# A change to a kernel

A Trainium2 kernel in Tile for eight cores. Each change is traced through the code before it is run; then its result is given, and at the end why.

## The inputs

From the reference program:

~~~python
D_MODEL = 2048
BATCH = 1
SEQ = 256
DEPTH = 1
PLE_DIM = 256
HGRN_HEADS = 8
HGRN_HEAD_DIM = 128
HGRN_WIDTH = HGRN_HEADS * HGRN_HEAD_DIM
HGRN_CHUNK = 64
MOBA_HEADS = 8
MOBA_HEAD_DIM = 128
MOBA_WIDTH = MOBA_HEADS * MOBA_HEAD_DIM
MOBA_BLOCK = 256
MOBA_TOPK = 3
MOBA_QBLOCK = 64
ROPE_THETA = 10000.0
N_GROUPS = 4
EXPERTS_PER_GROUP = 8
N_EXPERTS = N_GROUPS * EXPERTS_PER_GROUP
TOPK_IN_GROUP = 2
D_EXPERT = 512
MOE_ROW_BLOCK = 128
IN_COLS = 4 * HGRN_WIDTH + 3 * MOBA_WIDTH + 2 * D_MODEL
EPS = 1e-6
NEG_INF = -1e30
kernel_name = "hybrid_hgrn2_moba_hmoe_block"
_drawn_inputs = setup_float32
def setup_float32(seed: int = 0) -> dict:
    key = jax.random.key(0)
    ks = jax.random.split(key, 20)
    f32 = jnp.float32
    nrm = lambda k, shape, s: jax.random.normal(k, shape, f32) * s
    gain = lambda k, shape: 1.0 + 0.02 * jax.random.normal(k, shape, f32)
    return {
        "x": nrm(ks[0], (BATCH, SEQ, D_MODEL), 1.0),
        "p": nrm(ks[1], (DEPTH, BATCH, SEQ, PLE_DIM), 1.0),
        "norm_mix_g": gain(ks[2], (DEPTH, D_MODEL)),
        "w_in": nrm(ks[3], (DEPTH, D_MODEL, IN_COLS), D_MODEL ** -0.5),
        "hgrn_lb_raw": nrm(ks[4], (DEPTH + 1, HGRN_WIDTH), 0.5),
        "hgrn_norm_g": gain(ks[5], (DEPTH, HGRN_HEAD_DIM)),
        "w_up_hgrn": nrm(ks[6], (DEPTH, HGRN_WIDTH, D_MODEL), HGRN_WIDTH ** -0.5),
        "w_up_moba": nrm(ks[7], (DEPTH, MOBA_WIDTH, D_MODEL), MOBA_WIDTH ** -0.5),
        "w_out": nrm(ks[8], (DEPTH, D_MODEL, D_MODEL), D_MODEL ** -0.5),
        "norm_ffn_g": gain(ks[9], (DEPTH, D_MODEL)),
        "w_router_group": nrm(ks[10], (DEPTH, D_MODEL, N_GROUPS), D_MODEL ** -0.5),
        "w_router_expert": nrm(ks[11], (DEPTH, D_MODEL, N_EXPERTS), D_MODEL ** -0.5),
        "w_exp_gate": nrm(ks[12], (DEPTH, N_EXPERTS, D_MODEL, D_EXPERT), D_MODEL ** -0.5),
        "w_exp_up": nrm(ks[13], (DEPTH, N_EXPERTS, D_MODEL, D_EXPERT), D_MODEL ** -0.5),
        "w_exp_down": nrm(ks[14], (DEPTH, N_EXPERTS, D_EXPERT, D_MODEL), D_EXPERT ** -0.5),
        "norm_ple_g": gain(ks[15], (DEPTH, D_MODEL)),
        "w_ple_gate": nrm(ks[16], (DEPTH, D_MODEL, D_MODEL), D_MODEL ** -0.5),
        "w_ple_proj": nrm(ks[17], (DEPTH, PLE_DIM, D_MODEL), PLE_DIM ** -0.5),
        "norm_final_g": gain(ks[18], (D_MODEL,)),
    }
def setup_float32(seed=0):
    import zlib
    import numpy as np
    out = dict(_drawn_inputs(seed))
    spreads = {}
    factors = {'hgrn_norm_g': 3.319, 'norm_ple_g': 49.601, 'norm_final_g': 8.09, 'norm_ffn_g': 2.817}
    for name, (base, spread) in spreads.items():
        noise = np.random.default_rng([zlib.crc32(name.encode()), seed]).standard_normal(out[name].shape)
        drawn = base * np.exp(spread * noise) if base else spread * noise
        out[name] = __import__('jax').numpy.asarray(drawn.astype(out[name].dtype))
    for name, factor in factors.items():
        out[name] = (out[name] * factor).astype(out[name].dtype)
    return out
def setup_inputs():
    return {k: jnp.asarray(v).astype(jnp.bfloat16) for k, v in setup_float32(0).items()}
~~~

## The kernel

This version passes the check below. Parts that the changes do not touch are left out, as marked.

~~~python
import numpy as np
import ml_dtypes
from contextlib import ExitStack
import concourse.bass as bass
import concourse.tile as tile
from concourse import mybir
from concourse.libnrt import PhysicalAddress, get_dma_mask_from_physical, logical_to_physical_core_id
BF = mybir.dt.bfloat16
H16 = mybir.dt.float16
F32 = mybir.dt.float32
U8 = mybir.dt.uint8
I32 = mybir.dt.int32
A = mybir.ActivationFunctionType
O = mybir.AluOpType
AX = mybir.AxisListType
ET = mybir.EngineType
ALL8 = ("core_a", "core_b", "hbm")
GROUPS = [list(range(8))]
EPS = 1e-6
D = 2048
NLE = "natural_log_exp_and_others"
EXPSET = "exp_and_others"
def input_shard_spec():
    return {
        "hgrn_lb_raw": (None, ALL8),
# ... lines 26 to 39 left out
def _constants():
# ... lines 41 to 44 left out
    rot = np.zeros((128, 128))
    rot[p[:64] + 64, p[:64]] = -1.0
    rot[p[64:] - 64, p[64:]] = 1.0
    tri = (p[:, None] < p[None, :]).astype(np.float32)
    iota = np.tile(np.arange(32)[None, :], (128, 1))
    ehot = (p[:, None] // 32 == np.arange(4)[None, :]).astype(np.float32)
    b = np.concatenate([np.eye(128), tri, rot, iota, ehot], 1).astype(np.float32)
    m = [(p[:, None] == p[None, :])]
    for l in range(7):
        h = 1 << l
# ... lines 55 to 57 left out
def kernel(tc, ins, outs):
# ... lines 59 to 63 left out
    pid = nc.partition_id()
    V, S, G, T, SP = nc.vector, nc.scalar, nc.gpsimd, nc.tensor, nc.sync
    w_in = ins["w_in"][0]
    with ExitStack() as ctx:
# ... lines 68 to 71 left out
        def ps(shape, dt=F32):
            return pp.tile(shape, dt, name="ps", tag="ps")
        def sb(name, shape, dt=F32, tag=None, bufs=None):
            if tag is None:
                return mp.tile(shape, dt, name=name)
            return mp.tile(shape, dt, name=name, tag=tag, bufs=bufs or 1)
        def tmp(name, shape=(128, 256), dt=F32):
            return mp.tile(list(shape), dt, name=name, tag="t1", bufs=8)
        def big(name, tag, dt, pat, **kw):
            n = 4160 if dt in (BF, H16) else 2080
            t = mp.tile([128, n], dt, name=name, tag=tag)
            return t[:, 0:n - n // 65].rearrange(pat, **kw)
        dmas = []
        def wload(srcs, shape, sub=None, into=None):
            t = wp.tile([128] + shape, BF, name="w", tag="w") if into is None else into
            dsts = [t[:]] if sub is None else sub(t)
            for d_, s_ in zip(dsts, srcs):
                i_ = SP.dma_start(out=d_, in_=s_)
                if len(dmas) >= 3:
                    tc.add_manual_dep(
                        i_.ins, dmas[-3].ins.name,
                        mybir.DependencyInfo(mybir.DependencyClass.Sync, mybir.DependencyReason.DATA),
                        reason="pace the weight stream",
                    )
                dmas.append(i_)
            return t
        def allgather(stream, send, recv, pat="R p f -> S p R f"):
            with tc.collective(replica_groups=GROUPS, shared_outs=[recv], sems=1, stream=stream) as cc:
                (r,) = cc.sems
                inc = cc.remote_dma_broadcast_einops(recv, send, remote_sem=r, repeat=pat)
                cc.wait_inc(r, inc, acquire=[recv])
        def to_rank0(stream, send, recv, a):
            with tc.collective(replica_groups=GROUPS, shared_outs=[recv[:, a]], sems=1, stream=stream) as cc:
                (r,) = cc.sems
                for arm in tc.SwitchCoreId([ET.Pool], n=256):
                    rank = arm.logical % 8
                    to = logical_to_physical_core_id(arm.logical - rank, arm.node_id_4, trn_type="TRN2")
                    pa, mask = PhysicalAddress.from_phys(to), get_dma_mask_from_physical(arm.pa.phys, to)
                    cc.remote_dma(recv[:, a, rank, :], send, remote_sem=r, pid=pa.pnc, routing_id=pa.rid, dma_engine_mask=mask)
                    if rank == 0:
                        n = 0
                        for k in range(8):
                            src = logical_to_physical_core_id(arm.logical + k, arm.node_id_4, trn_type="TRN2")
                            n += bin(get_dma_mask_from_physical(src, to)).count("1")
                        cc.wait_inc(r, n, acquire=[recv[:, a]])
        def kp(ap):
            return ap.rearrange("(k p) c -> p k c", p=128)
        def head_cols(base):
            return kp(w_in[:, bass.ds(pid * 128 + base, 128)])
        ctx.enter_context(tc.manual_schedule(engines={ET.PE, ET.Activation, ET.DVE, ET.SP}))
        cstb = sb("cstb", [128, 420], BF)
        S.dma_start(out=cstb[:], in_=cb_d[:, :])
        x_sb = big("x_sb", "B0", BF, "p (a d) -> p a d", a=2)
        xs = ins["x"][0].rearrange("(a p) d -> p a d", p=128)
        for a in range(2):
            SP.dma_start(out=x_sb[:, a, :], in_=xs[:, a, :])
        rows = sb("rows", [19, 128], BF)
        S.dma_start(out=rows[0:16, :], in_=ins["norm_mix_g"][0].rearrange("(k p) -> k p", p=128))
        SP.dma_start(out=rows[16:17, :], in_=ins["hgrn_norm_g"][:, :])
        SP.dma_start(out=rows[17:19, :], in_=ins["hgrn_lb_raw"][:, :])
        identb, trib, rotb = cstb[:, 0:128], cstb[:, 128:256], cstb[:, 256:384]
        iotab, ehot = cstb[:, 384:416], cstb[:, 416:420]
# ... lines 134 to 137 left out
        SP.dma_start(out=rows2[0:2, :], in_=ins["norm_ple_g"][0].rearrange("(k p) -> k p", p=128))
        SP.dma_start(out=rows2[2:4, :], in_=ins["norm_ffn_g"][0].rearrange("(k p) -> k p", p=128))
# ... lines 140 to 145 left out
        SP.dma_start(out=cstm[:], in_=cm_d[:, :].rearrange("p (l c) -> p l c", l=8))
        w_mk = wload([head_cols(5120)], [16, 128])
        trigf = sb("trigf", [128, 512], H16)
        SP.dma_start(out=trigf[:], in_=trig_d[:, :])
# ... lines 150 to 158 left out
        gfin_b = sb("gfin_b", [128, 256], BF)
        wr_b = sb("wr_b", [128, 2, 36], BF)
        grow = sb("grow", [1, 512], BF)
        SP.dma_start(out=grow[:, 0:256], in_=ins["norm_ffn_g"][:, :])
        SP.dma_start(out=grow[:, 256:512], in_=ins["norm_final_g"][:].rearrange("(a d) -> a d", a=1))
        SP.dma_start(out=wr_b[:, :, 0:4], in_=kp(ins["w_router_group"][0]))
        SP.dma_start(out=wr_b[:, :, 4:36], in_=kp(ins["w_router_expert"][0]))
        epsb = sb("epsb", [128, 1])
# ... lines 167 to 169 left out
        onesb = sb("onesb", [128, 128], BF)
        G.memset(onesb[:], 1.0)
        identf = sb("identf", [128, 128])
        G.tensor_copy(out=identf[:], in_=identb)
        identh = sb("identh", [128, 128], H16)
        G.tensor_copy(out=identh[:], in_=identb)
        causal = sb("causal", [128, 128])
        G.tensor_scalar(out=causal[:], in0=trib, scalar1=-1e30, scalar2=None, op0=O.mult)
# ... lines 178 to 182 left out
        S.activation(out=jk[0][:], in_=x_sb[:, 0, :], func=A.Square, accum_out=ss0[:, 0:1])
# ... lines 184 to 186 left out
        V.tensor_copy(out=par[:], in_=pr[:])
        g_mix, g_hn, lbr = par[:, 0:16], par[:, 16:17], par[:, 17:19]
        V.scalar_tensor_tensor(out=jk[1][:], in0=x_sb[:, 1, :], scalar=1.0, in1=x_sb[:, 1, :], op0=O.mult, op1=O.mult,
                               accum_out=ss0[:, 1:2])
# ... lines 191 to 203 left out
        V.tensor_sub(out=th[:], in0=lbr[:, 0:1], in1=lbr[:, 1:2])
        V.tensor_scalar(out=th[:], in0=th[:], scalar1=-80.0, scalar2=None, op0=O.max)
# ... lines 206 to 221 left out
        G.tensor_copy(out=xo[:], in_=x_sb[:, :, bass.ds(pid * 256, 256)])
        S.preload_act_table_set(EXPSET)
        lb = sb("lb", [128, 1])
        V.tensor_scalar(out=lb[:], in0=th[:], scalar1=1.0, scalar2=None, op0=O.add)
        V.reciprocal(out=lb[:], in_=lb[:])
        hA = sb("hA", [128, 1])
        V.tensor_scalar(out=hA[:], in0=lb[:], scalar1=-0.5, scalar2=0.5, op0=O.mult, op1=O.add)
        hB = sb("hB", [128, 1])
        V.tensor_scalar(out=hB[:], in0=lb[:], scalar1=0.5, scalar2=0.5, op0=O.mult, op1=O.add)
        gn = sb("gn", [128, 1])
        V.tensor_scalar(out=gn[:], in0=g_hn, scalar1=0.25, scalar2=None, op0=O.mult)
        def projT(w, two):
            p_ = ps([128, 256])
            for kt in range(16):
                T.matmul(p_[:], lhsT=w(kt), rhs=xh[:, kt, :], start=kt == 0, stop=kt == 15 and not two)
                if two:
                    T.matmul(p_[:], lhsT=w(kt), rhs=xl[:, kt, :], start=False, stop=kt == 15)
            return p_
        p_f = ps([128, 256])
        prb = ps([128, 256])
        for kt in range(16):
# ... lines 243 to 246 left out
        V.tensor_copy(out=rsB[:], in_=prb[:])
        cosR = sb("cosR", [128, 256], tag="cosR")
        sinR = sb("sinR", [128, 256])
        G.tensor_mul(out=cosR[:], in0=trigf[:, 0:256], in1=rsB[:])
        G.tensor_mul(out=sinR[:], in0=trigf[:, 256:512], in1=rsB[:])
        def gate_z(p_, name):
            z = tmp(name)
            V.tensor_mul(out=z[:], in0=p_[:], in1=rsB[:])
            return z
        def tanh_half(z, name, out=None):
            t_ = tmp(name) if out is None else out
            S.activation(out=t_[:] if out is None else out, in_=z[:], func=A.Tanh, scale=0.5)
            return t_
# ... lines 260 to 262 left out
        V.tensor_scalar(out=fg[:], in0=tf[:], scalar1=hA[:, 0:1], scalar2=hB[:, 0:1], op0=O.mult, op1=O.add)
        V.tensor_scalar(out=fg[:], in0=fg[:], scalar1=1e-19, scalar2=None, op0=O.max)
        kk_ = sb("kk", [128, 256], tag="kk")
        V.tensor_scalar(out=kk_[:], in0=fg[:], scalar1=-1.0, scalar2=1.0, op0=O.mult, op1=O.add)
        kk16 = sb("kk16", [128, 256], H16)
        G.tensor_copy(out=kk16[:], in_=kk_[:])
# ... lines 269 to 272 left out
        V.scalar_tensor_tensor(out=q2[:], in0=tq[:], scalar=1.0, in1=zq[:], op0=O.add, op1=O.mult)
        q16 = sb("q16", [128, 256], H16)
        G.tensor_copy(out=q16[:], in_=q2[:])
        S.preload_act_table_set(NLE)
        lf = tmp("lf")
        S.activation(out=lf[:], in_=fg[:], func=A.Ln)
        bb = sb("bb", [128, 256], tag="bb")
        V.tensor_tensor_scan(out=bb[:], data0=onesf[:], data1=lf[:], initial=0.0, op0=O.mult, op1=O.add)
# ... lines 281 to 310 left out
        V.scalar_tensor_tensor(out=og3[:], in0=tog[:], scalar=1.0, in1=zog[:], op0=O.add, op1=O.mult)
        V.tensor_scalar(out=og3[:], in0=og3[:], scalar1=gn[:, 0:1], scalar2=None, op0=O.mult)
        vh = sb("vh", [128, 2, 128], tag="vh")
        vm = sb("vm", [128, 2, 128], H16)
        for a in range(2):
            S.activation(out=vh[:, a, :], in_=p_v[:, a, 0:128], func=A.Copy, scale=rs[:, a:a + 1])
            S.activation(out=vm[:, a, :], in_=p_v[:, a, 128:256], func=A.Copy, scale=rs[:, a:a + 1])
        def level(l):
            p_s = ps([128, 2, 128])
            for i in range(2):
                sl = slice(i * 128, (i + 1) * 128)
                if l < 0:
                    T.matmul(p_s[:, i, :], lhsT=kk16[:, sl], rhs=q16[:, sl], start=True, stop=True)
                else:
                    T.matmul(p_s[:, i, :], lhsT=qk[:, l, sl], rhs=qk[:, l, sl], start=True, stop=True)
            V.copy_predicated(out=acc[:], mask=cstm[:, l + 1:l + 2, :].to_broadcast([128, 2, 128]), data=p_s[:])
        def rope_rot(p_, i):
            S.activation(out=kr[:, i, :], in_=p_[:], func=A.Copy)
            p_r = ps([128, 256])
            T.matmul(p_r[:], lhsT=rotb, rhs=kr[:, i, :], start=True, stop=True)
            return p_r
        def rope(p_, p_r, i):
            t_ = tmp("ra")
            V.tensor_mul(out=t_[:], in0=p_[:], in1=cosR[:])
            u_ = tmp("rb")
            V.tensor_mul(out=u_[:], in0=p_r[:], in1=sinR[:])
            V.tensor_add(out=kq[:, i, :], in0=t_[:], in1=u_[:])
# ... lines 338 to 347 left out
        S.activation(out=sc01[:], in_=p_s7[:], func=A.Copy)
# ... lines 349 to 354 left out
        S.activation(out=osq[:], in_=p_o[:], func=A.Square)
# ... lines 356 to 360 left out
        T.matmul(p_m[:], lhsT=onesf[:, 0:128], rhs=osq[:], start=True, stop=True)
        def gate_proj(nm, j, two):
            return projT(lambda kt: w_g[nm, kt // 8][:, kt % 8, j * 128:(j + 1) * 128], two)
        rso = tmp("rso")
        S.activation(out=rso[:], in_=p_m[:], func=A.Ln, scale=0.25 / 128.0, bias=epsb[:, 0:1])
        S.activation(out=rso[:], in_=rso[:], func=A.Exp, scale=-0.5)
        V.tensor_mul(out=rso[:], in0=rso[:], in1=og3[:])
        oh = tmp("oh")
        V.tensor_mul(out=oh[:], in0=p_o[:], in1=rso[:])
        def hilo(send, src):
            V.tensor_copy(out=send[:, 0:256], in_=src)
            V.tensor_sub(out=send[:, 256:512], in0=src, in1=send[:, 0:256])
        sndH = sb("sndH", [128, 512], H16)
# ... lines 374 to 376 left out
        scale = 128.0 ** -0.5
        P_ = [sb("P0", [128, 128], H16), sb("P1", [128, 256], H16)]
# ... lines 379 to 408 left out
        PT = sb("PT", [128, 3, 128], H16)
        V.tensor_copy(out=PT[:], in_=p_t[:])
# ... lines 411 to 417 left out
        V.tensor_copy(out=sndA[:], in_=p_om[:])
        allgather("e1a", sndA[:], evA[:])
        tanh_half(gate_z(p_gb0, "gz"), "", out=gt["b"][:, 0, :])
        def up_h(j):
            p_ = ps([128, 256])
            for r in range(8):
                for i in range(2):
                    T.matmul(p_[:], lhsT=w_uh[:, r, j * 128:(j + 1) * 128], rhs=evH[:, r, i * 256:(i + 1) * 256],
                             start=r == 0 and i == 0, stop=r == 7 and i == 1)
            return p_
        def gated(nm, j, p_):
            m_ = tmp("m" + nm)
            V.scalar_tensor_tensor(out=m_[:], in0=gt[nm][:, j, :], scalar=1.0, in1=p_[:], op0=O.add, op1=O.mult)
            return m_
        def up_m(j):
            p_ = ps([128, 256])
            for r in range(8):
                T.matmul(p_[:], lhsT=w_um[:, r, j * 128:(j + 1) * 128], rhs=evA[:, r, :], start=r == 0, stop=r == 7)
            return p_
        sndM = [sb("sndM%d" % j, [128, 512], H16) for j in range(2)]
        evM = []
        def merge(j, ma, p_):
            m_ = gated("b", j, p_)
            V.tensor_add(out=m_[:], in0=m_[:], in1=ma[:])
            hilo(sndM[j], m_[:])
            evM.append(big("evM%d" % j, "B%d" % j, H16, "p (r f) -> p r f", r=8))
            allgather("e2%d" % j, sndM[j][:], evM[j])
# ... lines 445 to 456 left out
        V.tensor_copy(out=par2[:], in_=pr2[:])
        g_ple, g_ffn = par2[:, 0:2], par2[:, 2:4]
        V.tensor_scalar(out=g_ple, in0=g_ple, scalar1=1.0 / 32.0, scalar2=None, op0=O.mult)
        p_gr = ps([128, 512])
        T.matmul(p_gr[:], lhsT=onesb[0:1, :], rhs=grow[:], start=True, stop=True)
        V.tensor_copy(out=gffn_b[:], in_=p_gr[:, 0:256])
        V.tensor_copy(out=gfin_b[:], in_=p_gr[:, 256:512])
        wr = sb("wr", [128, 2, 36])
        for j in range(2):
            V.tensor_scalar(out=wr[:, j, :], in0=wr_b[:, j, :], scalar1=g_ffn[:, j:j + 1], scalar2=None, op0=O.mult)
# ... lines 467 to 477 left out
        x1 = sb("x1", [128, 2, 256])
        x1T = sb("x1T", [128, 2, 256])
        x1g = sb("x1g", [128, 512], BF, tag="vh")
        jk2 = sb("jk2", [128, 256], BF)
# ... lines 482 to 500 left out
        V.tensor_reduce(out=lg[:].rearrange("p a f -> p (a f)"), in_=evL[:].rearrange("p r f -> p f r"), axis=AX.X, op=O.add)
        rs2 = sb("rs2", [128, 2, 1])
        S.activation(out=rs2[:], in_=lg[:, :, 36:37], func=A.Ln, scale=1.0 / D, bias=epsb[:, 0:1])
        S.activation(out=rs2[:], in_=rs2[:], func=A.Exp, scale=-0.5)
        gmx = sb("gmx", [128, 2, 1])
        V.reduce_max(out=gmx[:], in_=lg[:, :, 0:4], axis=AX.X)
        goh = sb("goh", [128, 2, 4])
        V.tensor_tensor(out=goh[:], in0=lg[:, :, 0:4], in1=gmx[:].to_broadcast([128, 2, 4]), op=O.is_equal)
        V.tensor_scalar(out=goh[:], in0=goh[:], scalar1=1e30, scalar2=-1e30, op0=O.mult, op1=O.add)
        em = sb("em", [128, 2, 32])
# ... lines 511 to 514 left out
        m8 = sb("m8", [128, 2, 8])
        for a in range(2):
            V.max(out=m8[:, a, :], in_=em[:, a, :])
        own = sb("own", [128, 2, 5])
        V.tensor_copy(out=own[:, :, 0:4], in_=em[:, :, bass.ds(pid * 4, 4)])
        sel = sb("sel", [128, 2, 4])
        selb = sb("selb", [128, 2, 4], BF)
        V.tensor_tensor(out=selb[:], in0=own[:, :, 0:4], in1=m8[:, :, 1:2].to_broadcast([128, 2, 4]), op=O.is_ge)
        p_c = ps([128, 2, 4])
        T.matmul(p_c[:, 0, :], lhsT=trib, rhs=selb[:, 0, :], start=True, stop=True)
        T.matmul(p_c[:, 1, :], lhsT=onesb[:], rhs=selb[:, 0, :], start=True, stop=False)
        T.matmul(p_c[:, 1, :], lhsT=trib, rhs=selb[:, 1, :], start=False, stop=True)
        V.tensor_scalar(out=sel[:], in0=selb[:], scalar1=-1000.0, scalar2=1000.0, op0=O.mult, op1=O.add)
        pos = sb("pos", [128, 2, 4])
        V.tensor_add(out=pos[:], in0=sel[:], in1=p_c[:])
        selmb = sb("selmb", [128, 2, 4, 32], BF)
        V.tensor_tensor(out=selmb[:].rearrange("p a e s -> p (a e) s"),
                        in0=iotab.unsqueeze(1).to_broadcast([128, 8, 32]),
                        in1=pos[:].rearrange("p a e -> p (a e)").unsqueeze(2).to_broadcast([128, 8, 32]), op=O.is_equal)
        xg = sb("xg", [128, 16, 128], BF, tag="B4")
        for k4 in range(4):
            p_g = ps([128, 4, 128])
# ... lines 537 to 544 left out
            else:
                S.activation(out=xg[:, k4 * 4:k4 * 4 + 4, :], in_=p_g[:], func=A.Copy)
        ev6 = mp.tile([128, 2, 8, 130], F32, name="ev6", tag="B3")
        G.memset(ev6[:], 0.0)
        gd = sb("gd", [128, 2, 4])
        V.tensor_sub(out=gd[:], in0=lg[:, :, 0:4], in1=gmx[:].to_broadcast([128, 2, 4]))
        V.tensor_mul(out=gd[:], in0=gd[:], in1=rs2[:].to_broadcast([128, 2, 4]))
        gsum = sb("gsum", [128, 2, 1])
        ge = sb("ge", [128, 2, 4])
        for a in range(2):
            S.activation(out=ge[:, a, :], in_=gd[:, a, :], func=A.Exp, accum_out=gsum[:, a, :])
        V.tensor_copy(out=own[:, :, 4:5], in_=m8[:, :, 1:2])
        V.tensor_sub(out=own[:], in0=own[:], in1=m8[:, :, 0:1].to_broadcast([128, 2, 5]))
        V.tensor_mul(out=own[:], in0=own[:], in1=rs2[:].to_broadcast([128, 2, 5]))
        eo = sb("eo", [128, 2, 5])
        S.activation(out=eo[:], in_=own[:], func=A.Exp)
        S.preload_act_table_set(EXPSET)
        den = sb("den", [128, 2, 1])
        V.scalar_tensor_tensor(out=den[:], in0=eo[:, :, 4:5], scalar=1.0, in1=gsum[:], op0=O.add, op1=O.mult)
        V.reciprocal(out=den[:], in_=den[:])
        inf5 = sb("inf5", [128, 2, 5])
        V.tensor_mul(out=inf5[:, :, 0:4], in0=eo[:, :, 0:4], in1=den[:].to_broadcast([128, 2, 4]))
        V.tensor_copy(out=inf5[:, :, 4:5], in_=rs2[:])
        selmf = sb("selmf", [128, 2, 128], tag="cosR")
        G.tensor_copy(out=selmf[:], in_=selmb[:].rearrange("p a e s -> p a (e s)"))
# ... lines 570 to 577 left out
        for kq_ in range(4):
# ... lines 579 to 590 left out
            if kq_ == 0:
                p_i = ps([128, 5])
                for a in range(2):
                    T.matmul(p_i[:], lhsT=selmf[:, a, :], rhs=inf5[:, a, :], start=a == 0, stop=a == 1)
                p_st = ps([128, 256], BF)
                for a in range(2):
                    T.transpose(p_st[:, a * 128:(a + 1) * 128], selmb[:, a, :, :].rearrange("p e s -> p (e s)"), identb)
        slot = sb("slot", [128, 5])
        V.tensor_copy(out=slot[:], in_=p_i[:])
        rs_s = slot[:, 4:5]
# ... lines 601 to 605 left out
        V.tensor_scalar(out=hrs[:], in0=rs_s, scalar1=0.5, scalar2=None, op0=O.mult)
        wsr = sb("wsr", [128, 1])
        V.tensor_scalar(out=wsr[:], in0=ws[:], scalar1=rs_s, scalar2=hrs[:, 0:1], op0=O.mult, op1=O.mult)
        selT = sb("selT", [128, 256], BF)
        V.tensor_copy(out=selT[:], in_=p_st[:])
        x1Tg = sb("x1Tg", [128, 2, 256])
        for j in range(2):
            V.tensor_scalar(out=x1Tg[:, j, :], in0=x1T[:, j, :], scalar1=g_ple[:, j:j + 1], scalar2=None, op0=O.mult)
# ... lines 614 to 620 left out
            T.transpose(p_at[:, k, :], act[:, k * 128:(k + 1) * 128], identb)
        actT = sb("actT", [128, 4, 128], BF, tag="q2")
        V.tensor_copy(out=actT[:], in_=p_at[:])
        sndY = big("sndY", "B2", BF, "p (a s c) -> p a s c", a=2, s=8)
        for n in range(4):
            p_y = [ps([128, 256]) for _ in range(2)]
            for e in range(4):
                wd = wload([wd_d[e, :, n * 512:(n + 1) * 512].rearrange("(k p) d -> p k d", p=128)], [4, 512])
                for i in range(2):
                    for k in range(4):
                        T.matmul(p_y[i][32 * e:32 * e + 32, :], lhsT=actT[:, k, 32 * e:32 * e + 32],
                                 rhs=wd[:, k, i * 256:(i + 1) * 256], start=k == 0, stop=k == 3, tile_position=(0, 32 * e))
            yb = sb("yb", [128, 512], BF, tag="yb", bufs=2)
            V.tensor_copy(out=yb[:, 0:256], in_=p_y[0][:])
            S.activation(out=yb[:, 256:512], in_=p_y[1][:], func=A.Copy)
            for a in range(2):
                p_z = ps([128, 512])
                T.matmul(p_z[:], lhsT=selT[:, a * 128:(a + 1) * 128], rhs=yb[:], start=True, stop=True)
                dst = sndY[:, a, 2 * n:2 * n + 2, :].rearrange("p s c -> p (s c)")
                if a == 0:
                    V.tensor_copy(out=dst, in_=p_z[:])
                else:
                    S.activation(out=dst, in_=p_z[:], func=A.Copy)
        w_pp = wload([kp(ins["w_ple_proj"][0])], [2, 256])
        p_sb = sb("p_sb", [128, 2, 256], BF)
        SP.dma_start(out=p_sb[:], in_=ins["p"][0, 0].rearrange("(a p) d -> p a d", p=128))
        w_pg = [wload([kp(ins["w_ple_gate"][0, kk * 1024:(kk + 1) * 1024, :])], [8, 256]) for kk in range(2)]
        evY = big("evY", "B0", BF, "p (a s c) -> p a s c", a=2, s=8)
        for a in range(2):
            allgather_pat = "R p S f -> S p R f"
            with tc.collective(replica_groups=GROUPS, shared_outs=[evY[:, a]], sems=1, stream="e4%d" % a) as cc:
                (r_,) = cc.sems
                inc = cc.remote_dma_broadcast_einops(evY[:, a], sndY[:, a], remote_sem=r_, rearrange=allgather_pat)
                cc.wait_inc(r_, inc, acquire=[evY[:, a]])
        p_pt = ps([128, 2, 256], BF)
        for a in range(2):
            for k in range(2):
# ... lines 658 to 661 left out
        for a in range(2):
            for k in range(2):
                T.matmul(p_pp[:, a, :], lhsT=pT[:, k, a * 128:(a + 1) * 128], rhs=w_pp[:, k, :], start=k == 0, stop=k == 1)
        hpp = sb("hpp", [128, 2, 256], tag="Ta")
        V.tensor_scalar(out=hpp[:], in0=p_pp[:], scalar1=0.5, scalar2=None, op0=O.mult)
        def rsqrt16(name, ss):
            u = sb(name + "u", [128, 1])
            V.tensor_scalar(out=u[:], in0=ss, scalar1=1.0 / D, scalar2=EPS, op0=O.mult, op1=O.add)
            yi = sb(name + "y", [128, 1], I32)
            V.tensor_scalar(out=yi[:], in0=u[:].bitcast(I32), scalar1=1, scalar2=None, op0=O.logical_shift_right)
            V.tensor_scalar(out=yi[:], in0=yi[:], scalar1=-1.0, scalar2=1597463007.0, op0=O.mult, op1=O.add)
            y = yi[:].bitcast(F32)
            w = sb(name + "w", [128, 1])
            for c in (3.0, 12.0):
                V.scalar_tensor_tensor(out=w[:], in0=y, scalar=u[:, 0:1], in1=y, op0=O.mult, op1=O.mult)
                V.scalar_tensor_tensor(out=y, in0=w[:], scalar=c, in1=y, op0=O.subtract, op1=O.mult)
            return y
        x2 = sb("x2", [128, 2, 256])
        sndP, ss2, evS = [], [], []
        evP = big("evP", "B1", BF, "p (a s c) -> p a s c", a=2, s=8)
        for a in range(2):
            sndP.append(sb("sndP%d" % a, [128, 2, 128], BF))
            ss2.append(sb("ss2%d" % a, [128, 4]))
            evS.append(sb("evS%d" % a, [128, 8, 4]))
            V.memset(ss2[a][:], 0.0)
        for a in range(2):
            for j in range(2):
                p_t2 = ps([128, 128])
                for r in range(8):
                    T.matmul(p_t2[:], lhsT=evY[:, a, r, j * 128:(j + 1) * 128], rhs=identb, start=r == 0, stop=r == 7)
                V.scalar_tensor_tensor(out=sndP[a][:, j, :], in0=p_t2[:], scalar=g_ple[:, j:j + 1],
                                       in1=x1Tg[:, j, a * 128:(a + 1) * 128], op0=O.mult, op1=O.add)
            allgather("e5a%d" % a, sndP[a][:].rearrange("p j t -> p (j t)"), evP[:, a])
            p_s2 = ps([128, 256])
            for r in range(8):
                T.matmul(p_s2[:], lhsT=identb, rhs=evY[:, a, r, :], start=r == 0, stop=r == 7)
            V.tensor_add(out=x2[:, a, :], in0=p_s2[:], in1=x1[:, a, :])
            S.activation(out=jk2[:], in_=x2[:, a, :], func=A.Square, accum_out=ss2[a][:, 0:1])
            allgather("e5b%d" % a, ss2[a][:], evS[a][:])
        hr3 = []
        for a in range(2):
            hs = sb("hs%d" % a, [128, 1])
            V.reduce_sum(out=hs[:], in_=evS[a][:, :, 0:1].rearrange("p r f -> p (r f)"), axis=AX.X)
            hr3.append(rsqrt16("hr%d" % a, hs[:]))
        x3 = sb("x3", [128, 2, 256], tag="Tb")
        p_z = []
        for a in range(2):
            p_ = ps([128, 256])
            for kt in range(16):
                r, j = kt // 2, kt % 2
                T.matmul(p_[:], lhsT=evP[:, a, r, j * 128:(j + 1) * 128], rhs=w_pg[kt // 8][:, kt % 8, :],
                         start=kt == 0, stop=kt == 15)
            p_z.append(p_)
        snd6 = [sb("snd6%d" % a, [128, 130]) for a in range(2)]
        for a in range(2):
            V.memset(snd6[a][:, 128:130], 0.0)
        for a in range(2):
            tz = tmp("tz")
            S.activation(out=tz[:], in_=p_z[a][:], func=A.Tanh, scale=hr3[a])
            V.scalar_tensor_tensor(out=tz[:], in0=tz[:], scalar=1.0, in1=hpp[:, a, :], op0=O.add, op1=O.mult)
            V.tensor_add(out=x3[:, a, :], in0=tz[:], in1=x2[:, a, :])
            S.activation(out=jk2[:], in_=x3[:, a, :], func=A.Square, accum_out=snd6[a][:, 128:129])
            V.tensor_mul(out=snd6[a][:, 0:128].bitcast(BF), in0=x3[:, a, :], in1=gfin_b[:])
            to_rank0("e6%d" % a, snd6[a][:], ev6, a)
        S.preload_act_table_set(NLE)
        od = outs[0][0].rearrange("(a p) d -> p a d", p=128)
        for a in range(2):
            sf = sb("sf%d" % a, [128, 1])
            V.reduce_sum(out=sf[:], in_=ev6[:, a, :, 128:129].rearrange("p r f -> p (r f)"), axis=AX.X)
            S.activation(out=sf[:], in_=sf[:], func=A.Ln, scale=1.0 / D, bias=epsb[:, 0:1])
            S.activation(out=sf[:], in_=sf[:], func=A.Exp, scale=-0.5)
            rf = sf[:, 0:1]
            ot = sb("ot%d" % a, [128, D], BF, tag="B%d" % (4 + a))
            o3 = ot[:].rearrange("p (r c) -> p r c", r=8)
            V.tensor_scalar(out=o3[:, 0:5, :], in0=ev6[:, a, 0:5, 0:128].bitcast(BF), scalar1=rf, scalar2=None, op0=O.mult)
# ... lines 737 to 739 left out
~~~

## The check

Each version is built for the chip and then run in the instruction-level simulator with its race detector on. The run must end, and the outputs must be finite and agree with the reference within bounds. A version can fail by a data race, a semaphore race, a deadlock, NaN or inf, wrong values, a read of memory that it has not written, or a refusal by the build. The simulator fills memory that was never written with NaN and refuses most reads of bytes that still belong to an earlier tile. Tile gives a tile its slot at its first write; tiles of one tag take their slots in the order in which the code first writes them, while other ready work may be reordered; a deadlock over slots is found when the kernel is built.

## Change 1, to the kernel above

~~~diff
--- before.py
+++ after.py
@@ -48,7 +48,7 @@
     tri = (p[:, None] < p[None, :]).astype(np.float32)
     iota = np.tile(np.arange(32)[None, :], (128, 1))
     ehot = (p[:, None] // 32 == np.arange(4)[None, :]).astype(np.float32)
-    b = np.concatenate([np.eye(128), tri, rot, iota, ehot], 1).astype(np.float32)
+    b = np.concatenate([np.eye(128), tri, rot, iota, ehot, p[:, None] % 32], 1).astype(np.float32)
     m = [(p[:, None] == p[None, :])]
     for l in range(7):
         h = 1 << l
@@ -119,7 +119,7 @@
         def head_cols(base):
             return kp(w_in[:, bass.ds(pid * 128 + base, 128)])
         ctx.enter_context(tc.manual_schedule(engines={ET.PE, ET.Activation, ET.DVE, ET.SP}))
-        cstb = sb("cstb", [128, 420], BF)
+        cstb = sb("cstb", [128, 421], BF)
         S.dma_start(out=cstb[:], in_=cb_d[:, :])
         x_sb = big("x_sb", "B0", BF, "p (a d) -> p a d", a=2)
         xs = ins["x"][0].rearrange("(a p) d -> p a d", p=128)
@@ -460,7 +460,7 @@
         p_gr = ps([128, 512])
         T.matmul(p_gr[:], lhsT=onesb[0:1, :], rhs=grow[:], start=True, stop=True)
         V.tensor_copy(out=gffn_b[:], in_=p_gr[:, 0:256])
-        V.tensor_copy(out=gfin_b[:], in_=p_gr[:, 256:512])
+        V.tensor_scalar(out=gfin_b[:], in0=p_gr[:, 256:512], scalar1=1.0 / 16.0, scalar2=None, op0=O.mult)
         wr = sb("wr", [128, 2, 36])
         for j in range(2):
             V.tensor_scalar(out=wr[:, j, :], in0=wr_b[:, j, :], scalar1=g_ffn[:, j:j + 1], scalar2=None, op0=O.mult)
@@ -515,22 +515,22 @@
         m8 = sb("m8", [128, 2, 8])
         for a in range(2):
             V.max(out=m8[:, a, :], in_=em[:, a, :])
-        own = sb("own", [128, 2, 5])
-        V.tensor_copy(out=own[:, :, 0:4], in_=em[:, :, bass.ds(pid * 4, 4)])
-        sel = sb("sel", [128, 2, 4])
-        selb = sb("selb", [128, 2, 4], BF)
-        V.tensor_tensor(out=selb[:], in0=own[:, :, 0:4], in1=m8[:, :, 1:2].to_broadcast([128, 2, 4]), op=O.is_ge)
-        p_c = ps([128, 2, 4])
+        selb = sb("selb", [128, 2, 32], BF)
+        V.tensor_tensor(out=selb[:], in0=em[:], in1=m8[:, :, 1:2].to_broadcast([128, 2, 32]), op=O.is_ge)
+        p_c = ps([128, 2, 32])
         T.matmul(p_c[:, 0, :], lhsT=trib, rhs=selb[:, 0, :], start=True, stop=True)
         T.matmul(p_c[:, 1, :], lhsT=onesb[:], rhs=selb[:, 0, :], start=True, stop=False)
         T.matmul(p_c[:, 1, :], lhsT=trib, rhs=selb[:, 1, :], start=False, stop=True)
-        V.tensor_scalar(out=sel[:], in0=selb[:], scalar1=-1000.0, scalar2=1000.0, op0=O.mult, op1=O.add)
-        pos = sb("pos", [128, 2, 4])
+        sel = sb("sel", [128, 2, 32])
+        V.tensor_scalar(out=sel[:], in0=selb[:], scalar1=-512.0, scalar2=512.0, op0=O.mult, op1=O.add)
+        pos = sb("pos", [128, 2, 32], BF)
         V.tensor_add(out=pos[:], in0=sel[:], in1=p_c[:])
+        pos_o = sb("pos_o", [128, 2, 4], BF)
+        V.tensor_copy(out=pos_o[:], in_=pos[:, :, bass.ds(pid * 4, 4)])
         selmb = sb("selmb", [128, 2, 4, 32], BF)
         V.tensor_tensor(out=selmb[:].rearrange("p a e s -> p (a e) s"),
                         in0=iotab.unsqueeze(1).to_broadcast([128, 8, 32]),
-                        in1=pos[:].rearrange("p a e -> p (a e)").unsqueeze(2).to_broadcast([128, 8, 32]), op=O.is_equal)
+                        in1=pos_o[:].rearrange("p a e -> p (a e)").unsqueeze(2).to_broadcast([128, 8, 32]), op=O.is_equal)
         xg = sb("xg", [128, 16, 128], BF, tag="B4")
         for k4 in range(4):
             p_g = ps([128, 4, 128])
@@ -545,7 +545,7 @@
             else:
                 S.activation(out=xg[:, k4 * 4:k4 * 4 + 4, :], in_=p_g[:], func=A.Copy)
         ev6 = mp.tile([128, 2, 8, 130], F32, name="ev6", tag="B3")
-        G.memset(ev6[:], 0.0)
+        G.memset(ev6[:], 1.0)
         gd = sb("gd", [128, 2, 4])
         V.tensor_sub(out=gd[:], in0=lg[:, :, 0:4], in1=gmx[:].to_broadcast([128, 2, 4]))
         V.tensor_mul(out=gd[:], in0=gd[:], in1=rs2[:].to_broadcast([128, 2, 4]))
@@ -553,6 +553,8 @@
         ge = sb("ge", [128, 2, 4])
         for a in range(2):
             S.activation(out=ge[:, a, :], in_=gd[:, a, :], func=A.Exp, accum_out=gsum[:, a, :])
+        own = sb("own", [128, 2, 5])
+        V.tensor_copy(out=own[:, :, 0:4], in_=em[:, :, bass.ds(pid * 4, 4)])
         V.tensor_copy(out=own[:, :, 4:5], in_=m8[:, :, 1:2])
         V.tensor_sub(out=own[:], in0=own[:], in1=m8[:, :, 0:1].to_broadcast([128, 2, 5]))
         V.tensor_mul(out=own[:], in0=own[:], in1=rs2[:].to_broadcast([128, 2, 5]))
@@ -592,9 +594,6 @@
                 p_i = ps([128, 5])
                 for a in range(2):
                     T.matmul(p_i[:], lhsT=selmf[:, a, :], rhs=inf5[:, a, :], start=a == 0, stop=a == 1)
-                p_st = ps([128, 256], BF)
-                for a in range(2):
-                    T.transpose(p_st[:, a * 128:(a + 1) * 128], selmb[:, a, :, :].rearrange("p e s -> p (e s)"), identb)
         slot = sb("slot", [128, 5])
         V.tensor_copy(out=slot[:], in_=p_i[:])
         rs_s = slot[:, 4:5]
@@ -606,8 +605,6 @@
         V.tensor_scalar(out=hrs[:], in0=rs_s, scalar1=0.5, scalar2=None, op0=O.mult)
         wsr = sb("wsr", [128, 1])
         V.tensor_scalar(out=wsr[:], in0=ws[:], scalar1=rs_s, scalar2=hrs[:, 0:1], op0=O.mult, op1=O.mult)
-        selT = sb("selT", [128, 256], BF)
-        V.tensor_copy(out=selT[:], in_=p_st[:])
         x1Tg = sb("x1Tg", [128, 2, 256])
         for j in range(2):
             V.tensor_scalar(out=x1Tg[:, j, :], in0=x1T[:, j, :], scalar1=g_ple[:, j:j + 1], scalar2=None, op0=O.mult)
@@ -621,37 +618,90 @@
             T.transpose(p_at[:, k, :], act[:, k * 128:(k + 1) * 128], identb)
         actT = sb("actT", [128, 4, 128], BF, tag="q2")
         V.tensor_copy(out=actT[:], in_=p_at[:])
-        sndY = big("sndY", "B2", BF, "p (a s c) -> p a s c", a=2, s=8)
+        expand = sb("expand", [32, 32, 32], BF, tag="B5")
+        G.tensor_copy(out=expand[:], in_=identb[0:32, 0:32].unsqueeze(2).to_broadcast([32, 32, 32]))
+        slot_i = sb("slot_i", [128, 1])
+        G.tensor_copy(out=slot_i[:], in_=cstb[:, 420:421])
+        selT = big("selT", "B0", BF, "p (r t) -> p r t", r=16)[:, 0:8, :]
+        p_pt2 = ps([32, 256], BF)
+        for a in range(2):
+            T.transpose(p_pt2[:, a * 128:(a + 1) * 128], pos[:, a, :], identb)
+        posT = sb("posT", [32, 256], BF)
+        V.tensor_copy(out=posT[:], in_=p_pt2[:])
+        for r in range(8):
+            p_r = ps([128, 256])
+            T.matmul(p_r[:], lhsT=expand[:, 4 * r:4 * r + 4, :].rearrange("k e s -> k (e s)"), rhs=posT[:], start=True, stop=True)
+            V.tensor_scalar(out=selT[:, r, :], in0=p_r[:], scalar1=slot_i[:, 0:1], scalar2=None, op0=O.is_equal)
+        sndY = sb("sndY", [128, 8, 256], BF, tag="B4")
+        evY = big("evY", "B2", BF, "p (r c) -> p r c", r=16)[:, 0:8, :]
+        evP = big("evP", "B1", BF, "p (j r t) -> p j r t", j=2, r=8)
         for n in range(4):
             p_y = [ps([128, 256]) for _ in range(2)]
             for e in range(4):
-                wd = wload([wd_d[e, :, n * 512:(n + 1) * 512].rearrange("(k p) d -> p k d", p=128)], [4, 512])
+                src = [wd_d[e, :, n * 512 + i * 256:n * 512 + (i + 1) * 256].rearrange("(k p) d -> p k d", p=128) for i in range(2)]
+                if n == 3 and e == 3:
+                    wd = [wload([src[i]], [4, 256]) for i in range(2)]
+                else:
+                    w_ = wload([wd_d[e, :, n * 512:(n + 1) * 512].rearrange("(k p) d -> p k d", p=128)], [4, 512])
+                    wd = [w_[:, :, i * 256:(i + 1) * 256] for i in range(2)]
                 for i in range(2):
                     for k in range(4):
                         T.matmul(p_y[i][32 * e:32 * e + 32, :], lhsT=actT[:, k, 32 * e:32 * e + 32],
-                                 rhs=wd[:, k, i * 256:(i + 1) * 256], start=k == 0, stop=k == 3, tile_position=(0, 32 * e))
-            yb = sb("yb", [128, 512], BF, tag="yb", bufs=2)
-            V.tensor_copy(out=yb[:, 0:256], in_=p_y[0][:])
-            S.activation(out=yb[:, 256:512], in_=p_y[1][:], func=A.Copy)
-            for a in range(2):
-                p_z = ps([128, 512])
-                T.matmul(p_z[:], lhsT=selT[:, a * 128:(a + 1) * 128], rhs=yb[:], start=True, stop=True)
-                dst = sndY[:, a, 2 * n:2 * n + 2, :].rearrange("p s c -> p (s c)")
-                if a == 0:
-                    V.tensor_copy(out=dst, in_=p_z[:])
+                                 rhs=wd[i][:, k, :], start=k == 0, stop=k == 3, tile_position=(0, 32 * e))
+            V.tensor_copy(out=sndY[:, 2 * n, :], in_=p_y[0][:])
+            y_last = S.activation(out=sndY[:, 2 * n + 1, :], in_=p_y[1][:], func=A.Copy)
+        w_pg = [wload([kp(ins["w_ple_gate"][0, 0:1024, :])], [8, 256])]
+        w_pp = wload([kp(ins["w_ple_proj"][0])], [2, 256])
+        p_sb = sb("p_sb", [128, 2, 256], BF, tag="sndH")
+        SP.dma_start(out=p_sb[:], in_=ins["p"][0, 0].rearrange("(a p) d -> p a d", p=128))
+        w_pg.append(wload([kp(ins["w_ple_gate"][0, 1024:2048, :])], [8, 256]))
+        tc.add_manual_dep(dmas[-1].ins, y_last.ins.name,
+                          mybir.DependencyInfo(mybir.DependencyClass.Sync, mybir.DependencyReason.DATA),
+                          reason="behind the expert outputs")
+        with tc.collective(replica_groups=GROUPS, shared_outs=[evY], sems=1, stream="e4") as cc:
+            (r_,) = cc.sems
+            inc = cc.remote_dma_broadcast_einops(evY, sndY[:], remote_sem=r_, rearrange="R p S f -> S p R f")
+            cc.wait_inc(r_, inc, acquire=[evY])
+        def rsqrt16(name, u, n):
+            yi = sb(name + "y", [128, n], I32)
+            V.tensor_scalar(out=yi[:], in0=u[:].bitcast(I32), scalar1=1, scalar2=None, op0=O.logical_shift_right)
+            V.tensor_scalar(out=yi[:], in0=yi[:], scalar1=-1.0, scalar2=1597463007.0, op0=O.mult, op1=O.add)
+            y = yi[:].bitcast(F32)
+            w = sb(name + "w", [128, n])
+            for c in (3.0, 12.0):
+                if n == 1:
+                    V.scalar_tensor_tensor(out=w[:], in0=y, scalar=u[:, 0:1], in1=y, op0=O.mult, op1=O.mult)
                 else:
-                    S.activation(out=dst, in_=p_z[:], func=A.Copy)
-        w_pp = wload([kp(ins["w_ple_proj"][0])], [2, 256])
-        p_sb = sb("p_sb", [128, 2, 256], BF)
-        SP.dma_start(out=p_sb[:], in_=ins["p"][0, 0].rearrange("(a p) d -> p a d", p=128))
-        w_pg = [wload([kp(ins["w_ple_gate"][0, kk * 1024:(kk + 1) * 1024, :])], [8, 256]) for kk in range(2)]
-        evY = big("evY", "B0", BF, "p (a s c) -> p a s c", a=2, s=8)
-        for a in range(2):
-            allgather_pat = "R p S f -> S p R f"
-            with tc.collective(replica_groups=GROUPS, shared_outs=[evY[:, a]], sems=1, stream="e4%d" % a) as cc:
-                (r_,) = cc.sems
-                inc = cc.remote_dma_broadcast_einops(evY[:, a], sndY[:, a], remote_sem=r_, rearrange=allgather_pat)
-                cc.wait_inc(r_, inc, acquire=[evY[:, a]])
+                    V.tensor_mul(out=w[:], in0=y, in1=y)
+                    V.tensor_mul(out=w[:], in0=w[:], in1=u[:])
+                V.scalar_tensor_tensor(out=y, in0=w[:], scalar=c, in1=y, op0=O.subtract, op1=O.mult)
+            return y
+        x2T = sb("x2T", [128, 2, 256], tag="Tb")
+        sq = sb("sq", [128, 2, 256], BF, tag="sndM0")
+        sndP = sb("sndP", [128, 2, 256], BF, tag="sndM1")
+        ss2 = sb("ss2", [128, 4])
+        V.memset(ss2[:], 0.0)
+        evS = sb("evS", [128, 8, 4])
+        p_t2 = [ps([128, 256]) for _ in range(2)]
+        for j in range(2):
+            for r in range(8):
+                T.matmul(p_t2[j][:], lhsT=evY[:, r, j * 128:(j + 1) * 128], rhs=selT[:, r, :], start=r == 0, stop=r == 7)
+            V.scalar_tensor_tensor(out=sndP[:, j, :], in0=p_t2[j][:], scalar=g_ple[:, j:j + 1], in1=x1Tg[:, j, :],
+                                   op0=O.mult, op1=O.add)
+            allgather("e5%d" % j, sndP[:, j, :], evP[:, j])
+            V.tensor_add(out=x2T[:, j, :], in0=p_t2[j][:], in1=x1T[:, j, :])
+            S.activation(out=sq[:, j, :], in_=x2T[:, j, :], func=A.Square)
+        p_s2 = [ps([128, 256]) for _ in range(2)]
+        p_ss = ps([128, 2])
+        for a in range(2):
+            for r in range(8):
+                T.matmul(p_s2[a][:], lhsT=selT[:, r, a * 128:(a + 1) * 128], rhs=evY[:, r, :], start=r == 0, stop=r == 7)
+            if a == 0:
+                for i in range(2):
+                    for j in range(2):
+                        T.matmul(p_ss[:, i:i + 1], lhsT=sq[:, j, i * 128:(i + 1) * 128], rhs=onesb[:, 0:1], start=j == 0, stop=j == 1)
+        V.tensor_scalar(out=ss2[:, 0:2], in0=p_ss[:], scalar1=1.0 / D, scalar2=EPS / 8.0, op0=O.mult, op1=O.add)
+        allgather("e5s", ss2[:], evS[:])
         p_pt = ps([128, 2, 256], BF)
         for a in range(2):
             for k in range(2):
@@ -663,74 +713,47 @@
             for k in range(2):
                 T.matmul(p_pp[:, a, :], lhsT=pT[:, k, a * 128:(a + 1) * 128], rhs=w_pp[:, k, :], start=k == 0, stop=k == 1)
         hpp = sb("hpp", [128, 2, 256], tag="Ta")
-        V.tensor_scalar(out=hpp[:], in0=p_pp[:], scalar1=0.5, scalar2=None, op0=O.mult)
-        def rsqrt16(name, ss):
-            u = sb(name + "u", [128, 1])
-            V.tensor_scalar(out=u[:], in0=ss, scalar1=1.0 / D, scalar2=EPS, op0=O.mult, op1=O.add)
-            yi = sb(name + "y", [128, 1], I32)
-            V.tensor_scalar(out=yi[:], in0=u[:].bitcast(I32), scalar1=1, scalar2=None, op0=O.logical_shift_right)
-            V.tensor_scalar(out=yi[:], in0=yi[:], scalar1=-1.0, scalar2=1597463007.0, op0=O.mult, op1=O.add)
-            y = yi[:].bitcast(F32)
-            w = sb(name + "w", [128, 1])
-            for c in (3.0, 12.0):
-                V.scalar_tensor_tensor(out=w[:], in0=y, scalar=u[:, 0:1], in1=y, op0=O.mult, op1=O.mult)
-                V.scalar_tensor_tensor(out=y, in0=w[:], scalar=c, in1=y, op0=O.subtract, op1=O.mult)
-            return y
-        x2 = sb("x2", [128, 2, 256])
-        sndP, ss2, evS = [], [], []
-        evP = big("evP", "B1", BF, "p (a s c) -> p a s c", a=2, s=8)
-        for a in range(2):
-            sndP.append(sb("sndP%d" % a, [128, 2, 128], BF))
-            ss2.append(sb("ss2%d" % a, [128, 4]))
-            evS.append(sb("evS%d" % a, [128, 8, 4]))
-            V.memset(ss2[a][:], 0.0)
-        for a in range(2):
-            for j in range(2):
-                p_t2 = ps([128, 128])
+        S.activation(out=hpp[:], in_=p_pp[:], func=A.Copy, scale=0.5)
+        hx = x1
+        for a in range(2):
+            V.tensor_add(out=hx[:, a, :], in0=p_s2[a][:], in1=x1[:, a, :])
+            V.tensor_add(out=hx[:, a, :], in0=hx[:, a, :], in1=hpp[:, a, :])
+        p_zz = [ps([128, 256]) for _ in range(2)]
+        for j in range(2):
+            for a in range(2):
                 for r in range(8):
-                    T.matmul(p_t2[:], lhsT=evY[:, a, r, j * 128:(j + 1) * 128], rhs=identb, start=r == 0, stop=r == 7)
-                V.scalar_tensor_tensor(out=sndP[a][:, j, :], in0=p_t2[:], scalar=g_ple[:, j:j + 1],
-                                       in1=x1Tg[:, j, a * 128:(a + 1) * 128], op0=O.mult, op1=O.add)
-            allgather("e5a%d" % a, sndP[a][:].rearrange("p j t -> p (j t)"), evP[:, a])
-            p_s2 = ps([128, 256])
-            for r in range(8):
-                T.matmul(p_s2[:], lhsT=identb, rhs=evY[:, a, r, :], start=r == 0, stop=r == 7)
-            V.tensor_add(out=x2[:, a, :], in0=p_s2[:], in1=x1[:, a, :])
-            S.activation(out=jk2[:], in_=x2[:, a, :], func=A.Square, accum_out=ss2[a][:, 0:1])
-            allgather("e5b%d" % a, ss2[a][:], evS[a][:])
-        hr3 = []
-        for a in range(2):
-            hs = sb("hs%d" % a, [128, 1])
-            V.reduce_sum(out=hs[:], in_=evS[a][:, :, 0:1].rearrange("p r f -> p (r f)"), axis=AX.X)
-            hr3.append(rsqrt16("hr%d" % a, hs[:]))
+                    kt = 2 * r + j
+                    T.matmul(p_zz[a][:], lhsT=evP[:, j, r, a * 128:(a + 1) * 128], rhs=w_pg[kt // 8][:, kt % 8, :],
+                             start=j == 0 and r == 0, stop=j == 1 and r == 7)
+        u2 = sb("u2", [128, 2])
+        V.tensor_reduce(out=u2[:], in_=evS[:, :, 0:2].rearrange("p r f -> p f r"), axis=AX.X, op=O.add)
+        hr = rsqrt16("hr", u2, 2)
         x3 = sb("x3", [128, 2, 256], tag="Tb")
-        p_z = []
-        for a in range(2):
-            p_ = ps([128, 256])
-            for kt in range(16):
-                r, j = kt // 2, kt % 2
-                T.matmul(p_[:], lhsT=evP[:, a, r, j * 128:(j + 1) * 128], rhs=w_pg[kt // 8][:, kt % 8, :],
-                         start=kt == 0, stop=kt == 15)
-            p_z.append(p_)
         snd6 = [sb("snd6%d" % a, [128, 130]) for a in range(2)]
         for a in range(2):
-            V.memset(snd6[a][:, 128:130], 0.0)
-        for a in range(2):
-            tz = tmp("tz")
-            S.activation(out=tz[:], in_=p_z[a][:], func=A.Tanh, scale=hr3[a])
-            V.scalar_tensor_tensor(out=tz[:], in0=tz[:], scalar=1.0, in1=hpp[:, a, :], op0=O.add, op1=O.mult)
-            V.tensor_add(out=x3[:, a, :], in0=tz[:], in1=x2[:, a, :])
-            S.activation(out=jk2[:], in_=x3[:, a, :], func=A.Square, accum_out=snd6[a][:, 128:129])
+            G.memset(snd6[a][:, 128:130], EPS / 8.0)
+        l16 = sb("l16", [128, 1])
+        G.memset(l16[:], float(np.log(16.0)))
+        tz = [tmp("tz") for _ in range(2)]
+        for a in range(2):
+            S.activation(out=tz[a][:], in_=p_zz[a][:], func=A.Tanh, scale=hr[:, a:a + 1])
+        for a in range(2):
+            V.tensor_mul(out=tz[a][:], in0=tz[a][:], in1=hpp[:, a, :])
+            V.tensor_add(out=x3[:, a, :], in0=tz[a][:], in1=hx[:, a, :])
+            S.activation(out=jk2[:], in_=x3[:, a, :], func=A.Square, scale=float(D) ** -0.5, accum_out=snd6[a][:, 128:129])
             V.tensor_mul(out=snd6[a][:, 0:128].bitcast(BF), in0=x3[:, a, :], in1=gfin_b[:])
             to_rank0("e6%d" % a, snd6[a][:], ev6, a)
         S.preload_act_table_set(NLE)
         od = outs[0][0].rearrange("(a p) d -> p a d", p=128)
-        for a in range(2):
-            sf = sb("sf%d" % a, [128, 1])
-            V.reduce_sum(out=sf[:], in_=ev6[:, a, :, 128:129].rearrange("p r f -> p (r f)"), axis=AX.X)
-            S.activation(out=sf[:], in_=sf[:], func=A.Ln, scale=1.0 / D, bias=epsb[:, 0:1])
-            S.activation(out=sf[:], in_=sf[:], func=A.Exp, scale=-0.5)
-            rf = sf[:, 0:1]
+        uf = [sb("uf%d" % a, [128, 1]) for a in range(2)]
+        for a in range(2):
+            V.tensor_reduce(out=uf[a][:], in_=ev6[:, a, :, 128:130], axis=AX.XY, op=O.add)
+            if a == 0:
+                rf = rsqrt16("rf", uf[0], 1)
+            else:
+                S.activation(out=uf[1][:], in_=uf[1][:], func=A.Ln)
+                S.activation(out=uf[1][:], in_=uf[1][:], func=A.Exp, scale=-0.5, bias=l16[:, 0:1])
+                rf = uf[1][:, 0:1]
             ot = sb("ot%d" % a, [128, D], BF, tag="B%d" % (4 + a))
             o3 = ot[:].rearrange("p (r c) -> p r c", r=8)
             V.tensor_scalar(out=o3[:, 0:5, :], in0=ev6[:, a, 0:5, 0:128].bitcast(BF), scalar1=rf, scalar2=None, op0=O.mult)
~~~

### Trace

1. The hunks, in order.
 - `_constants`: one more column, `p % 32`; `cstb` goes from 420 to 421 columns.
 - `gfin_b` is scaled by 1/16.
 - Routing: `selb`, `sel`, `pos` cover 32 experts; `pos` is BF; new `pos_o`; PSUM tile `p_c` is [128,2,32].
 - `ev6` memset becomes 1.0; `own` moves down; `p_st` and the old `selT` go.
 - New `expand` (B5), `slot_i`, `selT` (B0), `posT`; `sndY` moves to B4, `evY` to B2, `evP` stays in B1 with layout j,r,t.
 - Expert loop: the last `wd` is loaded in halves, outputs go straight to `sndY`, `y_last` gates the last `w_pg` load.
 - Collectives: one `e4`, then `e50`, `e51`, `e5s`.
 - Tail: `hx`, `p_zz`, two-column `rsqrt16`, `uf` and `l16`.

2. Constants. `b` was 128+128+128+32+4 = 420 columns; now 421. `cb_d` and the tail of `_constants` are left out, so its declared width is not seen. Columns 0..419 keep their places. Column 420 holds 0..31, exact in bf16. `slot_i` copies it to fp32 before its first use as a scalar.

3. Routing. `selb` compares `em` with the second maximum. Experts outside the chosen group sit near -1e30, so they give 0. For `p_c`, the group on `[:, 0, :]` starts and stops before the one on `[:, 1, :]` starts in the same bank. The second start clears bits over the bank, as the Trainium skill's PSUM page says, but not data, and the first group is already complete. `pos` in bf16: a selected token has a count of at most 255, exact in 8 significant bits. An unselected one has 512 or more, rounded to a step of 4, and never lands in 0..31. `pos_o` takes columns pid*4..pid*4+3, so `selmb` on core 7 sees experts 28..31, as before. `own` is now written after `ge`; its first printed read is the following `V.tensor_sub`, and columns 0:4 and 4:5 are both written first.

4. Does the new `selT` match slot order? `expand[k,e,s]` is I[k,e]. For r=0 the lhsT is `expand[:, 0:4, :]`, 32 partitions by 128; output row 32e+s equals `posT[e, t]`. For r=3 it is experts 12..15, for r=7 experts 28..31. `is_equal` against row%32 gives 1 where the token has slot s. `actT[:, k, 32*e:...]` writes `p_y` rows 32e.., the same order. `p_pt2` is [32,256] BF, filled by transposes of [128,32]; each output run is 128 elements, even and 4-byte aligned, so the pairwise transpose writes stay in place. PSUM reads of bf16 are allowed.

5. Slots. `big` with BF gives n=4160, minus 64, 4096 = 16*256; `[:, 0:8, :]` uses half.
 - B0: of the printed tiles, `x_sb`, `evM0`, then `selT`, first written by DVE before the expert loop; `evM0` feeds x1, which is finished by then, though its reads are left out.
 - B4: `xg` (4096 bytes), `sndY` (8*256*2 = 4096), then `ot0`; `xg` feeds gate and up matmuls that precede `actT`.
 - B5: `expand`, then `ot1`; the earlier tenant is left out.
 - Tb: `x2T`, then `x3`. The last reader of `x2T` is the Square on ACT, which does not wait on anything later than `x3`. No cycle there.
 - `sndH`, `sndM0`, `sndM1`: if the old tiles carry these names as tags, their sends finished before. If not, `p_sb` costs what it did, and `sq` and `sndP` add 2048 bytes against 2048 for `x2`, 2048 for `yb`, 1024 for the old `sndP0/1` and 512 for `selT` removed.

6. SP order and the new dependency. Trips: n=0,e=0 one 512-wide load; a middle n=2,e=1 the same; n=3,e=3 two loads of [4,256]. `wd[i][:, k, :]` is [128,256] either way. Then `w_pg[0]`, `w_pp`, `p_sb`, `w_pg[1]`. Can `w_pg[1]` wait on something behind it? `dmas[-1]` is that load; it waits on `y_last`, the ACT copy at n=3, whose matmuls need only `wd` loads earlier on SP. That settles the cycle. The three long-lived weight tiles existed before too.

7. Collective `e4`. `sndY[:, 2n+i, :]` holds output columns (2n+i)*256.., so S indexes the destination. `evY[:, R, :]` is [slots, 256 own columns]. `p_t2[j]` is the sum over r of evY(cols j).T @ selT, [cols, 256 tokens]; it is added to `x1T`, in matching layout. `p_s2[a]` is [tokens, 256]. Both read evY after `wait_inc` acquires it, and every row of `sndY` is written because e=0..3 covers 128 partitions.

8. Sum of squares. `p_ss[:, i:i+1]`: groups i=0 and i=1 run one after the other in one bank, on disjoint columns; closed as in step 3. `sq` is written by ACT for both j before its matmuls. `ss2` columns 0:2 become sum/D + EPS/8, columns 2:4 keep the memset zero; eight ranks sum to mean + EPS in `u2`. Rounding of `sq` to bf16 averages over 2048 terms.

9. `rsqrt16` with n=2. First c=3: w = y²u, y becomes -2·y1. Then c=12: w = 4·y1²u, and (w-12)·(-2·y1) = 16·y2. The result is 16/sqrt, cancelled by `g_ple`/32, with the half meant for tanh. The n=2 branch computes the same w by two multiplies. `hr[:, a:a+1]` is a per-partition fp32 scale.

10. `p_zz`. j=0: r=0..7 for a=0, then a=1; j=1 likewise. The groups interleave, but each is its own PSUM tile, and two live tiles never share a bank. kt=2r+j selects weight rows r*256+j*128, matching `evP[:, j, r]`. From `p_s2[0]`, the tiles that must live together are at most `p_s2` twice, `p_ss`, `p_pt` and `p_pp`. `hx` on DVE frees `p_s2` without needing `p_zz`, so PE cannot be held for ever, given five slots; the pool's count is left out.

11. Is `hx = x1` used while the old value is still needed? `hx[:, a]` = p_s2 + x1 in place, then + `hpp`; x1 has no later printed reader. Then tanh·hpp + hx = x2 + (tanh+1)·hpp, the old formula. `hpp` now comes from an ACT Copy with scale 0.5 out of PSUM, which ScalarE may read.

12. Tail. The Square scale D^-0.5 makes column 128 a mean part, and column 129 keeps EPS/8; `uf` adds both over eight ranks, giving mean + EPS. a=0 uses 16·rsqrt; a=1 uses exp(-0.5·ln u + ln 16), the same factor; `gfin_b`/16 cancels it exactly, being a power of two. On ranks other than 0, `ev6` is 1.0, so u=16 and all stays finite; zeros would have given ln(0) without the old bias. Tanh and Square run under EXPSET, Ln and Exp after the NLE preload. The G memset covers columns 128:130 before ACT's accumulator write and the send, in tracked order.

13. Weighing. No printed line gives a fault. Residual risk: the unseen width of `cb_d`, the earlier tenants of B2 and B5, and the PSUM slot count. The riskiest new access is the remote write of `evY` into B2; `shared_outs=[evY]` with `cc.wait_inc(r_, inc, acquire=[evY])` closes it. The forecast is a pass.

Verdict before the run: it passes the check (chance of passing: 83 in 100).

### Result

The version passed the check.

## Why change 1 passed

A near version produced NaN or inf:

~~~text
concourse.bass_interp.WorkerFailure: Worker process crashed during simulation: 2 (exit code 1), 4 (exit code 1), 5 (exit code 1), 7 (exit code 1), 8 (exit code 1)
Worker 2 raised bass_rust.NonfiniteError: dt.float32@uf1_2253_set:[[1, 128], [1, 1]]_acted has 128 nonfinite elements, 100%
(The other workers' errors are in this exception's `raised`, and on stderr.)
~~~

From that version to this one:

~~~diff
--- before.py
+++ after.py
@@ -546,5 +546,5 @@
                 S.activation(out=xg[:, k4 * 4:k4 * 4 + 4, :], in_=p_g[:], func=A.Copy)
         ev6 = mp.tile([128, 2, 8, 130], F32, name="ev6", tag="B3")
-        G.memset(ev6[:], 0.0)
+        G.memset(ev6[:], 1.0)
         gd = sb("gd", [128, 2, 4])
         V.tensor_sub(out=gd[:], in0=lg[:, :, 0:4], in1=gmx[:].to_broadcast([128, 2, 4]))
~~~

The place most likely to break is the final norm on the seven cores that are not rank 0. `to_rank0` sends every core's `snd6` into rank 0's `recv[:, a, rank, :]`, and `wait_inc` stands only under `if rank == 0`. On the other cores `ev6` keeps what `G.memset(ev6[:], 1.0)` wrote, yet all cores run the tail.

The change drops the old guard: `S.activation(out=sf[:], in_=sf[:], func=A.Ln, scale=1.0 / D, bias=epsb[:, 0:1])` becomes `S.activation(out=uf[1][:], in_=uf[1][:], func=A.Ln)`. Epsilon now travels in the data, through `G.memset(snd6[a][:, 128:130], EPS / 8.0)`, so only the receiving core gets it. With 1.0, `V.tensor_reduce(out=uf[a][:], in_=ev6[:, a, :, 128:130], axis=AX.XY, op=O.add)` gives 8 × 2 = 16, whose logarithm is finite.

The near version's 0.0 gives a sum of 0 and Ln of 0. Its message names `uf1` after the activation, with 128 nonfinite elements of 128, and five failing workers. In the earlier kernel zeros were harmless because the bias `epsb` stood inside the Ln. The deciding rule is the code's own arithmetic, and the message confirms it.

The trace in hindsight. Step 12 decided it: "zeros would have given ln(0) without the old bias" is the near version's failure. Step 13 nevertheless ranked the `evY` write as the riskiest access.

Step 10 overcounts, on the safe side: `p_ss` need not live together with `p_pt` and `p_pp`, since its one reader, the `V.tensor_scalar` into `ss2[:, 0:2]`, waits for neither.

Steps 2, 5, 10 and 13 leaned on left-out lines: the width of `cb_d`, the tenants of B2 and B5, and the PSUM slot count. The pass settles that these cause no failure in the simulator; no run on the chip is shown.

To carry over. When an epsilon moves from a norm's bias into data that only one core receives, check what the other cores' buffer holds and whether a logarithm of it stays finite.
